# A change to a kernel

A Trainium2 kernel in Tile. Each change is traced through the code before it is run; then its result is given, and at the end why.

## The inputs

From the reference program:

~~~python
D_MODEL = 1024
BATCH = 1
SEQ = 512
DEPTH = 2
ATT_HEADS = 8
ATT_KV_HEADS = 2
ATT_HEAD_DIM = 64
ATT_GROUP = ATT_HEADS // ATT_KV_HEADS
WINDOW = 128
ATT_BLOCK = 128
ROPE_DIM = ATT_HEAD_DIM // 4
ROPE_THETA = 500000.0
M_HEADS = 4
M_QK_DIM = 64
M_V_DIM = 128
M_CHUNK = 64
D_FF = 4 * D_MODEL
EPS = 1e-6
ATT_Q_W = ATT_HEADS * ATT_HEAD_DIM
ATT_KV_W = ATT_KV_HEADS * ATT_HEAD_DIM
M_QK_W = M_HEADS * M_QK_DIM
M_V_W = M_HEADS * M_V_DIM
IN_WIDTHS = (ATT_Q_W, ATT_KV_W, ATT_KV_W, M_QK_W, M_QK_W, M_V_W, M_V_W, 2 * M_HEADS, 2 * D_MODEL)
D_IN = sum(IN_WIDTHS)
kernel_name = "hybrid_swa_mlstm_gated_block"
_drawn_inputs = setup_inputs
def setup_inputs(seed: int = 0) -> dict:
    key = jax.random.key(seed)
    ks = jax.random.split(key, 16)
    nrm = jax.random.normal
    f32 = jnp.float32
    x = nrm(ks[0], (BATCH, SEQ, D_MODEL), f32)
    norm_mix = 1.0 + 0.02 * nrm(ks[1], (DEPTH, D_MODEL), f32)
    w_in = nrm(ks[2], (DEPTH, D_MODEL, D_IN), f32) * D_MODEL ** -0.5
    att_q_norm = 1.0 + 0.02 * nrm(ks[3], (DEPTH, ATT_HEAD_DIM), f32)
    att_k_norm = 1.0 + 0.02 * nrm(ks[4], (DEPTH, ATT_HEAD_DIM), f32)
    att_sinks = 0.5 * nrm(ks[5], (DEPTH, ATT_HEADS), f32)
    i_bias = -1.0 + 0.1 * nrm(ks[6], (DEPTH, M_HEADS), f32)
    f_bias = 3.0 + 0.5 * nrm(ks[7], (DEPTH, M_HEADS), f32)
    m_gate_bias = jnp.concatenate([i_bias, f_bias], axis=-1)
    m_head_norm = 1.0 + 0.02 * nrm(ks[8], (DEPTH, M_V_W), f32)
    w_att_branch = nrm(ks[9], (DEPTH, ATT_Q_W, D_MODEL), f32) * ATT_Q_W ** -0.5
    w_m_branch = nrm(ks[10], (DEPTH, M_V_W, D_MODEL), f32) * M_V_W ** -0.5
    w_out = nrm(ks[11], (DEPTH, D_MODEL, D_MODEL), f32) * D_MODEL ** -0.5
    norm_ffn = 1.0 + 0.02 * nrm(ks[12], (DEPTH, D_MODEL), f32)
    w_ff1 = nrm(ks[13], (DEPTH, D_MODEL, D_FF), f32) * D_MODEL ** -0.5
    w_ff2 = nrm(ks[14], (DEPTH, D_FF, D_MODEL), f32) * D_FF ** -0.5
    return {"x": x, "norm_mix": norm_mix, "w_in": w_in, "att_q_norm": att_q_norm,
            "att_k_norm": att_k_norm, "att_sinks": att_sinks, "m_gate_bias": m_gate_bias,
            "m_head_norm": m_head_norm, "w_att_branch": w_att_branch, "w_m_branch": w_m_branch,
            "w_out": w_out, "norm_ffn": norm_ffn, "w_ff1": w_ff1, "w_ff2": w_ff2}
def setup_inputs(seed=0):
    import zlib
    import numpy as np
    out = dict(_drawn_inputs(seed))
    spreads = {}
    factors = {'norm_mix': 3.077,
     'att_q_norm': 8.0,
     'att_k_norm': 8.0,
     'att_sinks': 33.714,
     'm_head_norm': 7.728}
    for name, (base, spread) in spreads.items():
        noise = np.random.default_rng([zlib.crc32(name.encode()), seed]).standard_normal(out[name].shape)
        drawn = base * np.exp(spread * noise) if base else spread * noise
        out[name] = __import__('jax').numpy.asarray(drawn.astype(out[name].dtype))
    for name, factor in factors.items():
        out[name] = (out[name] * factor).astype(out[name].dtype)
    return out
~~~

## The kernel

This version passes the check below.

~~~python
from contextlib import ExitStack
import concourse.bass as bass
import concourse.tile as tile
from concourse import mybir
from concourse._compat import with_exitstack
from concourse.masks import make_identity
F32 = mybir.dt.float32
F32R = mybir.dt.float32r
I32 = mybir.dt.int32
AF = mybir.ActivationFunctionType
ALU = mybir.AluOpType
AX = mybir.AxisListType
P = 128
T = 512
NB = T // P
D = 1024
KT = D // P
DFF = 4096
DEPTH = 2
EPS = 1e-6
HQ, HKV, HD = 8, 2, 64
MH, MQK, MV = 4, 64, 128
ROPE = 16
C_Q, C_K, C_V, C_QM, C_VM, C_OM, C_IF, C_G = 0, 512, 640, 768, 1280, 1792, 2304, 2312
NEG = -1.0e30
@with_exitstack
def hybrid_kernel(ctx, tc, x, norm_mix, w_in, att_q_norm, att_k_norm, att_sinks, m_gate_bias,
                  m_head_norm, w_att_branch, w_m_branch, w_out, norm_ffn, w_ff1, w_ff2,
                  rope_cos, rope_sin, out):
    nc = tc.nc
    ve, sc, gp, pe = nc.vector, nc.scalar, nc.gpsimd, nc.tensor
    const = ctx.enter_context(tc.tile_pool(name="const", bufs=1))
    wraw = ctx.enter_context(tc.tile_pool(name="wraw", bufs=4))
    wsp = ctx.enter_context(tc.tile_pool(name="wsp", bufs=4))
    act = ctx.enter_context(tc.tile_pool(name="act", bufs=40))
    tmp = ctx.enter_context(tc.tile_pool(name="tmp", bufs=16))
    sgp = ctx.enter_context(tc.tile_pool(name="sgp", bufs=2))
    mid = ctx.enter_context(tc.tile_pool(name="mid", bufs=1))
    small = ctx.enter_context(tc.tile_pool(name="small", bufs=3))
    psum = ctx.enter_context(tc.tile_pool(name="psum", bufs=6, space=bass.MemoryType.PSUM))
    paux = ctx.enter_context(tc.tile_pool(name="paux", bufs=2, space=bass.MemoryType.PSUM))
    uid = [0]
    def nm(s):
        uid[0] += 1
        return f"{s}_{uid[0]}"
    def slot(dt=F32, shape=(P, T)):
        return act.tile(list(shape), dt, tag="a", name=nm("a"))
    def quad():
        return sgp.tile([P, 4, T], F32, tag="sg", name=nm("sg"))
    def temp(dt=F32):
        return tmp.tile([P, T], dt, tag="t", name=nm("t"))
    def bank(shape=(P, T)):
        return psum.tile(list(shape), F32, tag="mm", name=nm("mm"))
    def aux(shape=(P, T)):
        return paux.tile(list(shape), F32, tag="aux", name=nm("aux"))
    def sm(shape, tag, bufs=None):
        return small.tile(list(shape), F32, tag=tag, name=nm(tag), bufs=bufs)
    def f32(ap):
        return ap.bitcast(F32)
    ident = const.tile([P, P], F32, name="ident")
    make_identity(nc, ident)
    ones = const.tile([P, P], F32, name="ones")
    gp.memset(ones, 1.0)
    tri_u = const.tile([P, P], F32, name="tri_u")
    tri_l = const.tile([P, P], F32, name="tri_l")
    gp.affine_select(out=tri_u, in_=ones, compare_op=ALU.is_ge, fill=0.0, base=0,
                     pattern=[[1, P]], channel_multiplier=-1)
    gp.affine_select(out=tri_l, in_=ones, compare_op=ALU.is_ge, fill=0.0, base=0,
                     pattern=[[-1, P]], channel_multiplier=1)
    neg = const.tile([MH, P], F32, name="neg")
    gp.memset(neg, NEG)
    sel = const.tile([MH, MH, P], F32, name="sel")
    gp.affine_select(out=sel, in_=ones[:MH, 0:1].unsqueeze(2).to_broadcast([MH, MH, P]),
                     compare_op=ALU.is_equal, fill=0.0, base=0,
                     pattern=[[-1, MH], [0, P]], channel_multiplier=1)
    grow = const.tile([40, P], F32, name="grow")
    for l in range(DEPTH):
        nc.gpsimd.dma_start(grow[8 * l:8 * l + 8, :], norm_mix[l].rearrange("(k p) -> k p", p=P))
        nc.gpsimd.dma_start(grow[16 + 8 * l:24 + 8 * l, :], norm_ffn[l].rearrange("(k p) -> k p", p=P))
        nc.gpsimd.dma_start(grow[32 + 4 * l:36 + 4 * l, :], m_head_norm[l].rearrange("(k p) -> k p", p=P))
    gps = aux([P, 40])
    pe.transpose(gps, grow, ident[:40, :40])
    gcol = const.tile([P, 40], F32, name="gcol")
    ve.tensor_copy(gcol, gps)
    def g_mix(l, k):
        return gcol[:, 8 * l + k:8 * l + k + 1]
    def g_ffn(l, k):
        return gcol[:, 16 + 8 * l + k:17 + 8 * l + k]
    def g_head(l, k):
        return gcol[:, 32 + 4 * l + k:33 + 4 * l + k]
    cosx = const.tile([P, NB, ROPE], F32, name="cosx")
    sinx = const.tile([P, NB, ROPE], F32, name="sinx")
    nc.gpsimd.dma_start(cosx, rope_cos.rearrange("(b p) r -> p b r", p=P))
    nc.gpsimd.dma_start(sinx, rope_sin.rearrange("(b p) r -> p b r", p=P))
    gq = const.tile([P, DEPTH, HD], F32, name="gq")
    gk = const.tile([P, DEPTH, HD], F32, name="gk")
    sinks = const.tile([P, DEPTH, HQ], F32, name="sinks")
    gbias = const.tile([P, DEPTH, 2 * MH], F32, name="gbias")
    for dst, src in ((gq, att_q_norm), (gk, att_k_norm), (sinks, att_sinks), (gbias, m_gate_bias)):
        nc.gpsimd.dma_start(dst, src.partition_broadcast(P))
    gqs = const.tile([P, DEPTH, HD], F32, name="gqs")
    ve.tensor_scalar(gqs, gq, HD ** -0.5, None, op0=ALU.mult)
    def chunk(src, width=T):
        with tc.high_priority():
            raw = wraw.tile([P, T], F32, tag="w", name=nm("w"))
            off = 0
            for s in src:
                n = s.shape[1]
                nc.sync.dma_start(raw[:, off:off + n], s)
                off += n
            wh = wsp.tile([P, T], F32R, tag="wh", name=nm("wh"))
            wl = wsp.tile([P, T], F32R, tag="wl", name=nm("wl"))
            sc.activation(wh[:, :off], raw[:, :off], AF.Copy)
            ve.tensor_tensor(wl[:, :off], raw[:, :off], f32(wh[:, :off]), op=ALU.subtract)
        return wh, wl
    def split(src, scale=None, get=lambda: slot(F32R)):
        h, lo = get(), get()
        if scale is None:
            sc.activation(h, src, AF.Copy)
            ve.tensor_tensor(lo, src, f32(h), op=ALU.subtract)
        else:
            sc.activation(h, src, AF.Copy, scale=scale)
            ve.scalar_tensor_tensor(lo, src, scale, f32(h), op0=ALU.mult, op1=ALU.subtract)
        return h, lo
    def mm3(ps, sh, sl, mh, ml, first, last):
        pe.matmul(ps, sh, mh, start=first, stop=False)
        pe.matmul(ps, sh, ml, start=False, stop=False)
        pe.matmul(ps, sl, mh, start=False, stop=last)
    def feat_group(acts, srcs, evac):
        n = len(acts)
        ps = [bank() for _ in range(4)]
        for k in range(n):
            wh, wl = chunk(srcs(k))
            ah, al = acts[k]
            for m in range(4):
                c = slice(m * P, (m + 1) * P)
                mm3(ps[m], wh[:, c], wl[:, c], ah, al, k == 0, k == n - 1)
        with tc.high_priority():
            for m in range(4):
                evac(m, ps[m])
    def tok_group(acts, srcs, evac, width=T):
        n = len(acts)
        ps = [bank() for _ in range(4)]
        for k in range(n):
            wh, wl = chunk(srcs(k))
            ah, al = acts[k]
            for b in range(NB):
                c = slice(b * P, (b + 1) * P)
                mm3(ps[b][:, :width], ah[:, c], al[:, c], wh[:, :width], wl[:, :width],
                    k == 0, k == n - 1)
        with tc.high_priority():
            for b in range(NB):
                evac(b, ps[b][:, :width])
    def rsqrt(dst, v, tag):
        shape = list(v.shape)
        t = sm(shape, tag + "t")
        sc.activation(t, v, AF.Ln)
        sc.activation(dst, t, AF.Exp, scale=-0.5)
        t2 = sm(shape, tag + "u")
        ve.tensor_tensor(t2, dst, dst, op=ALU.mult)
        ve.tensor_tensor(t2, t2, v, op=ALU.mult)
        ve.tensor_scalar(t2, t2, -0.5, 1.5, op0=ALU.mult, op1=ALU.add)
        ve.tensor_tensor(dst, dst, t2, op=ALU.mult)
    class Norm:
        def __init__(self, gain):
            self.gain, self.acts, self.acc = gain, [], None
        def add(self, k, xt):
            self.acts.append(split(xt, self.gain(k)))
            sq = temp()
            sc.activation(sq, xt, AF.Square)
            if self.acc is None:
                self.acc = sq
            else:
                ve.tensor_tensor(self.acc, self.acc, sq, op=ALU.add)
        def finish(self):
            ps = aux([P, NB])
            for b in range(NB):
                pe.matmul(ps[:, b:b + 1], self.acc[:, b * P:(b + 1) * P], ones[:, 0:1],
                          start=True, stop=True)
            v = sm([P, NB], "nv")
            ve.tensor_scalar(v, ps, 1.0 / D, EPS, op0=ALU.mult, op1=ALU.add)
            col = sm([P, NB], "ncol")
            rsqrt(col, v, "nr")
            dg = temp()
            for b in range(NB):
                ve.tensor_scalar(dg[:, b * P:(b + 1) * P], ident, col[:, b:b + 1], None, op0=ALU.mult)
            pb = aux()
            pe.matmul(pb, ones, dg, start=True, stop=True)
            row = temp()
            sc.activation(row, pb, AF.Copy)
            return col, row
    xT = [const.tile([P, T], F32, name=f"xT{k}") for k in range(KT)]
    norm = Norm(lambda k: g_mix(0, k))
    for k2 in range(KT // 2):
        xin = [temp() for _ in range(2)]
        for i in range(2):
            k = 2 * k2 + i
            nc.scalar.dma_start(xin[i].rearrange("p (b c) -> p b c", b=NB),
                                x[0, :, k * P:(k + 1) * P].rearrange("(b p) c -> p b c", p=P))
        for i in range(2):
            k = 2 * k2 + i
            ps = aux()
            for b in range(NB):
                pe.transpose(ps[:, b * P:(b + 1) * P], xin[i][:, b * P:(b + 1) * P], ident)
            ve.tensor_copy(xT[k], ps)
            norm.add(k, xT[k])
    for l in range(DEPTH):
        W = w_in[l]
        def wcols(c0, n):
            return lambda k: [W[k * P:(k + 1) * P, c0:c0 + n]]
        acts = norm.acts
        col_row = [None]
        def inv():
            if col_row[0] is None:
                col_row[0] = norm.finish()
            return col_row[0]
        q_tok = [temp() for _ in range(NB)]
        kvi = mid.tile([P, NB, 264], F32, tag="kvi", name=nm("kvi"))
        def ev_q(b, ps):
            sc.activation(q_tok[b], ps, AF.Copy, scale=inv()[0][:, b:b + 1])
        def ev_kv(b, ps):
            sc.activation(kvi[:, b, :], ps, AF.Copy, scale=inv()[0][:, b:b + 1])
        tok_group(acts, wcols(C_Q, 512), ev_q)
        tok_group(acts, lambda k: [W[k * P:(k + 1) * P, C_K:C_K + 256],
                                   W[k * P:(k + 1) * P, C_IF:C_IF + 8]], ev_kv, width=264)
        col, row = inv()
        ig = sm([P, NB, MH], "ig", 1)
        fg = sm([P, NB, MH], "fg", 1)
        ve.tensor_tensor(ig, kvi[:, :, 256:260],
                         gbias[:, l:l + 1, 0:MH].to_broadcast([P, NB, MH]), op=ALU.add)
        ve.tensor_tensor(fg, kvi[:, :, 260:264],
                         gbias[:, l:l + 1, MH:].to_broadcast([P, NB, MH]), op=ALU.add)
        fa = sm([P, NB, MH], "fa", 1)
        ve.scalar_tensor_tensor(fa, fg, -1.0, fg, op0=ALU.mult, op1=ALU.min)
        sc.activation(fa, fa, AF.Exp)
        fw = sm([P, NB, MH], "fw", 1)
        ve.tensor_scalar(fw, fa, 1.0, None, op0=ALU.add)
        fr = sm([P, NB, MH], "fr", 1)
        ve.tensor_scalar(fr, fw, -1.0, None, op0=ALU.add)
        ve.tensor_tensor(fr, fa, fr, op=ALU.subtract)
        fl = sm([P, NB, MH], "fl", 1)
        sc.activation(fl, fw, AF.Ln)
        ve.tensor_tensor(fl, fl, fr, op=ALU.add)
        lf = sm([P, NB, MH], "lf", 1)
        ve.scalar_tensor_tensor(lf, fg, 0.0, fl, op0=ALU.min, op1=ALU.subtract)
        bps = aux([P, 3 * NB * MH])
        pe.matmul(bps[:, 0:16], tri_u, lf.rearrange("p b h -> p (b h)"), start=True, stop=True)
        pe.matmul(bps[:, 16:32], ones, lf.rearrange("p b h -> p (b h)"), start=True, stop=True)
        for b in range(NB):
            pe.matmul(bps[:MH, 32 + b:33 + b], lf[:, b, :], ones[:, 0:1], start=True, stop=True)
        bl = sm([P, 2, NB, MH], "bl", 1)
        ve.tensor_copy(bl.rearrange("p a b h -> p (a b h)"), bps[:, 0:32])
        gr = sm([MH, NB], "gr", 1)
        ve.tensor_copy(gr, bps[:MH, 32:36])
        acol = sm([P, NB, MH], "acol", 1)
        ve.tensor_tensor(acol, ig, bl[:, 0], op=ALU.subtract)
        bias = sm([P, NB, NB, MH], "bias", 1)
        for s in range(NB):
            ve.tensor_copy(bias[:, s, s, :], acol[:, s, :])
            for t in range(s + 1, NB):
                ve.tensor_tensor(bias[:, s, t, :], bias[:, s, t - 1, :], bl[:, 1, t - 1, :], op=ALU.add)
        aps = aux([MH, T])
        for b in range(NB):
            pe.transpose(aps[:, b * P:(b + 1) * P], acol[:, b, :], ident)
        cm = mid.tile([MH, T], F32, tag="cm", name=nm("cm"))
        mp = sm([MH, NB], "mp", 1)
        ve.memset(mp, 0.0)
        for b in range(NB):
            s_ = slice(b * P, (b + 1) * P)
            ve.tensor_tensor_scan(cm[:, s_], aps[:, s_], neg, mp[:, b:b + 1],
                                  op0=ALU.max, op1=ALU.max)
            if b + 1 < NB:
                ve.tensor_tensor(mp[:, b + 1:b + 2], cm[:, (b + 1) * P - 1:(b + 1) * P],
                                 gr[:, b:b + 1], op=ALU.add)
        cps = aux([P, NB * MH])
        for b in range(NB):
            pe.transpose(cps[:, b * MH:(b + 1) * MH], cm[:, b * P:(b + 1) * P], ident[:MH, :MH])
        em = sm([P, NB, MH], "em", 1)
        ve.tensor_tensor(em.rearrange("p b h -> p (b h)"), cps,
                         bl[:, 0].rearrange("p b h -> p (b h)"), op=ALU.add)
        sc.activation(em, em, AF.Exp, scale=-1.0)
        ssq = sm([P, NB, 10], "ssq", 1)
        for b in range(NB):
            sq = temp()
            gp.tensor_tensor(sq, q_tok[b], q_tok[b], op=ALU.mult)
            ve.tensor_reduce(ssq[:, b, 0:8], sq.rearrange("p (h d) -> p h d", d=HD), axis=AX.X, op=ALU.add)
        sqk = temp()
        gp.tensor_tensor(sqk.rearrange("p (b c) -> p b c", b=NB), kvi[:, :, 0:128], kvi[:, :, 0:128],
                         op=ALU.mult)
        ve.tensor_reduce(ssq[:, :, 8:10], sqk.rearrange("p (b h d) -> p b h d", b=NB, d=HD),
                         axis=AX.X, op=ALU.add)
        ve.tensor_scalar(ssq, ssq, 1.0 / HD, EPS, op0=ALU.mult, op1=ALU.add)
        rqk = sm([P, NB, 10], "rqk", 1)
        rsqrt(rqk, ssq, "rq")
        kT = mid.tile([P, 2, HKV, (NB + 1) * P], F32R, tag="mid10", name=nm("kT"))
        kTh, kTl = kT[:, 0], kT[:, 1]
        ve.memset(f32(kT[:, :, :, 0:P]), 0.0)
        v2 = mid.tile([P, 2, NB * HKV, 2, HD], F32R, tag="mid8", name=nm("v2"))
        vh, vl = v2[:, 0], v2[:, 1]
        for b in range(NB):
            v3 = kvi[:, b, 128:256].rearrange("p (h d) -> p h d", d=HD)
            bs = slice(b * HKV, (b + 1) * HKV)
            for i in range(2):
                sc.activation(vh[:, bs, i, :], v3, AF.Copy)
                ve.tensor_tensor(vl[:, bs, i, :], v3, f32(vh[:, bs, i, :]), op=ALU.subtract)
        def rope(n, xv, b, nh):
            r0 = 0 if nh == HQ else 8
            ve.tensor_tensor(xv, xv, rqk[:, b, r0:r0 + nh].unsqueeze(2).to_broadcast([P, nh, HD]), op=ALU.mult)
            g = gqs if nh == HQ else gk
            ve.tensor_tensor(xv, xv, g[:, l:l + 1, :].to_broadcast([P, nh, HD]), op=ALU.mult)
            t1 = sm([P, nh, ROPE], f"rp{nh}")
            t2 = sm([P, nh, ROPE], f"rq{nh}")
            gp.tensor_tensor(t1, xv[:, :, 0:ROPE], cosx[:, b:b + 1, :].to_broadcast([P, nh, ROPE]), op=ALU.mult)
            gp.tensor_tensor(t2[:, :, 0:8], xv[:, :, 8:16],
                             sinx[:, b:b + 1, 0:8].to_broadcast([P, nh, 8]), op=ALU.mult)
            gp.tensor_tensor(t2[:, :, 8:16], xv[:, :, 0:8],
                             sinx[:, b:b + 1, 8:16].to_broadcast([P, nh, 8]), op=ALU.mult)
            gp.tensor_tensor(xv[:, :, 0:ROPE], t1, t2, op=ALU.add)
        att_acts = [(slot(F32R), slot(F32R)) for _ in range(4)]
        def att_prep(b):
            kv3 = kvi[:, b, 0:128].rearrange("p (h d) -> p h d", d=HD)
            rope("k", kv3, b, HKV)
            ks = temp(F32R)
            ks5 = ks.rearrange("p (a h i d) -> p a h i d", a=2, h=HKV, i=2)
            for i in range(2):
                sc.activation(ks5[:, 0, :, i, :], kv3, AF.Copy)
                ve.tensor_tensor(ks5[:, 1, :, i, :], kv3, f32(ks5[:, 0, :, i, :]), op=ALU.subtract)
            ps = aux()
            for i in range(4):
                pe.transpose(ps[:, i * P:(i + 1) * P], f32(ks[:, i * P:(i + 1) * P]), ident)
            p3 = ps.rearrange("p (a h t) -> p a h t", a=2, h=HKV)
            sc.activation(kTh[:, :, (b + 1) * P:(b + 2) * P], p3[:, 0], AF.Copy)
            sc.activation(kTl[:, :, (b + 1) * P:(b + 2) * P], p3[:, 1], AF.Copy)
            q3 = q_tok[b].rearrange("p (h d) -> p h d", d=HD)
            rope("q", q3, b, HQ)
            qT = []
            for j in range(2):
                qs = temp(F32R)
                qs4 = qs.rearrange("p (h i d) -> p h i d", h=4, i=2)
                sc.activation(qs4[:, :, 0, :], q3[:, 4 * j:4 * j + 4, :], AF.Copy)
                ve.tensor_tensor(qs4[:, :, 1, :], q3[:, 4 * j:4 * j + 4, :], f32(qs4[:, :, 0, :]),
                                 op=ALU.subtract)
                ps = aux()
                for i in range(4):
                    pe.transpose(ps[:, i * P:(i + 1) * P], f32(qs[:, i * P:(i + 1) * P]), ident)
                t = temp(F32R)
                sc.activation(t, ps, AF.Copy)
                qT.append(t)
            return qT
        tri_i = tri_l.bitcast(I32)
        def att_block(b, qT):
            sp = [temp() for _ in range(2)]
            for hp in range(4):
                kv = hp // 2
                ps = aux()
                for i in range(2):
                    h = 2 * hp + i
                    lhs = qT[h // 4][:, (h % 4) * P:(h % 4 + 1) * P]
                    o = ps[:, i * 2 * P:(i + 1) * 2 * P]
                    pe.matmul(o, lhs, kTh[:, kv, b * P:(b + 2) * P], start=True, stop=False)
                    pe.matmul(o, lhs, kTl[:, kv, b * P:(b + 2) * P], start=False, stop=True)
                p4 = ps.rearrange("p (h w k) -> p h w k", h=2, w=2)
                dst = sp[kv][:, (hp % 2) * 2 * P:(hp % 2 + 1) * 2 * P].rearrange("p (h k) -> p h k", h=2)
                if b == 0:
                    ve.memset(dst, NEG)
                else:
                    sc.activation(dst, p4[:, :, 0, :], AF.Copy)
                ve.copy_predicated(dst, tri_i.unsqueeze(1).to_broadcast([P, 2, P]), p4[:, :, 1, :])
            for kv in range(HKV):
                s3 = sp[kv].rearrange("p (h k) -> p h k", h=4)
                m = sm([P, 4], "m")
                ve.tensor_reduce(m, s3, axis=AX.X, op=ALU.max)
                ve.tensor_tensor(m, m, sinks[:, l, 4 * kv:4 * kv + 4], op=ALU.max)
                ve.tensor_tensor(s3, s3, m.unsqueeze(2).to_broadcast([P, 4, P]), op=ALU.subtract)
                es = sm([P, 4], "es")
                ve.tensor_tensor(es, sinks[:, l, 4 * kv:4 * kv + 4], m, op=ALU.subtract)
                sc.activation(sp[kv], sp[kv], AF.Exp)
                sc.activation(es, es, AF.Exp)
                den = sm([P, 4], "den")
                ve.tensor_reduce(den, s3, axis=AX.X, op=ALU.add)
                ve.tensor_tensor(den, den, es, op=ALU.add)
                ve.reciprocal(den, den)
                ve.tensor_tensor(s3, s3, den.unsqueeze(2).to_broadcast([P, 4, P]), op=ALU.mult)
                pt = aux()
                for i in range(4):
                    pe.transpose(pt[:, i * P:(i + 1) * P], sp[kv][:, i * P:(i + 1) * P], ident)
                own = temp()
                parts = []
                if b == 0:
                    parts.append((pt, b))
                else:
                    ve.tensor_tensor(own.rearrange("p (h k) -> p h k", h=4),
                                     pt.rearrange("p (h k) -> p h k", h=4),
                                     tri_u.unsqueeze(1).to_broadcast([P, 4, P]), op=ALU.mult)
                    prev = temp()
                    ve.tensor_tensor(prev, pt, own, op=ALU.subtract)
                    parts += [(own, b), (prev, b - 1)]
                po = aux()
                for n, (src, kb) in enumerate(parts):
                    ph, pl = split(src, get=lambda: temp(F32R))
                    vhb = vh[:, kb * HKV + kv].rearrange("p i d -> p (i d)")
                    vlb = vl[:, kb * HKV + kv].rearrange("p i d -> p (i d)")
                    mm3(po, vhb, vlb, ph, pl, n == 0, n == len(parts) - 1)
                p4 = po.rearrange("p (j i t) -> p j i t", j=2, i=2)
                for i in range(2):
                    r = slice(64 * i, 64 * i + 64)
                    for j in range(2):
                        dh, dl = (a[r, b * P:(b + 1) * P] for a in att_acts[2 * kv + j])
                        sc.activation(dh, p4[r, j, i, :], AF.Copy)
                        ve.tensor_tensor(dl, p4[r, j, i, :], f32(dh), op=ALU.subtract)
        for b in range(NB):
            att_block(b, att_prep(b))
        qk_m = [None] * 4
        def ev_qk(m, ps):
            t = temp()
            ve.tensor_tensor(t, ps, row, op=ALU.mult)
            qk_m[m] = split(t, MQK ** -0.5) if m < 2 else split(t)
        feat_group(acts, wcols(C_QM, 512), ev_qk)
        def gate(g):
            sg = quad()
            def ev(m, ps):
                ve.tensor_tensor(sg[:, m, :], ps, row, op=ALU.mult)
            feat_group(acts, wcols(C_G + 512 * g, 512), ev)
            sc.activation(sg, sg, AF.Sigmoid)
            return sg
        sga = [gate(0), gate(1)]
        vm = mid.tile([P, NB, MH, MV + 1], F32, tag="mid10", name=nm("vm"))
        gp.memset(vm[:, :, :, MV:], 1.0)
        def ev_v(b, ps):
            sc.activation(vm[:, b, :, 0:MV], ps.rearrange("p (h v) -> p h v", h=MH), AF.Copy,
                          scale=col[:, b:b + 1])
        tok_group(acts, wcols(C_VM, 512), ev_v)
        hma = mid.tile([P, NB, T], F32, tag="mid8", name=nm("hm"))
        hm = [hma[:, b, :] for b in range(NB)]
        hss = sm([P, NB, MH], "hss", 1)
        for h in range(MH):
            r = slice(64 * (h % 2), 64 * (h % 2) + 64)
            qh, ql = qk_m[h // 2]
            kh, kl = qk_m[2 + h // 2]
            pb = aux()
            pe.matmul(pb, sel[:, h, :], cm, start=True, stop=True)
            cmb = temp()
            sc.activation(cmb, pb, AF.Copy)
            ws = []
            for s in range(NB):
                n = (NB - s) * P
                e = temp()
                ve.tensor_scalar(e[:, 0:P], cmb[:, s * P:(s + 1) * P], bias[:, s, s, h:h + 1], None, op0=ALU.max)
                sc.activation(e[:, 0:P], e[:, 0:P], AF.Exp, scale=-1.0, bias=bias[:, s, s, h:h + 1])
                for t in range(s + 1, NB):
                    eb = e[:, (t - s) * P:(t - s + 1) * P]
                    sc.activation(eb, cmb[:, t * P:(t + 1) * P], AF.Exp, scale=-1.0,
                                  bias=bias[:, s, t, h:h + 1])
                gp.affine_select(out=e[:, 0:P], in_=e[:, 0:P], compare_op=ALU.is_ge, fill=0.0,
                                 base=0, pattern=[[1, P]], channel_multiplier=-1)
                ps = aux()
                ks = slice(s * P, (s + 1) * P)
                mm3(ps[:, :n], kh[r, ks], kl[r, ks], qh[r, s * P:], ql[r, s * P:], True, True)
                ve.tensor_tensor(e[:, :n], e[:, :n], ps[:, :n], op=ALU.mult)
                ws.append(e)
            for t in range(NB):
                ps = aux([P, MV + 1])
                for s in range(t + 1):
                    pe.matmul(ps, ws[s][:, (t - s) * P:(t - s + 1) * P], vm[:, s, h, :],
                              start=s == 0, stop=s == t)
                dn = sm([P, 1], "dn")
                ve.scalar_tensor_tensor(dn, ps[:, MV:], -1.0, em[:, t, h:h + 1], op0=ALU.mult, op1=ALU.max)
                ve.tensor_tensor(dn, ps[:, MV:], dn, op=ALU.max)
                ve.reciprocal(dn, dn)
                hs = hm[t][:, h * MV:(h + 1) * MV]
                sc.activation(hs, ps[:, :MV], AF.Copy, scale=dn)
                sc.activation(ps[:, :MV], hs, AF.Square, accum_out=hss[:, t, h:h + 1])
        ve.tensor_scalar(hss, hss, 1.0 / MV, EPS, op0=ALU.mult, op1=ALU.add)
        hr = sm([P, NB, MH], "hr", 1)
        rsqrt(hr, hss, "hq")
        for t in range(NB):
            h3 = hm[t].rearrange("p (h v) -> p h v", h=MH)
            ve.tensor_tensor(h3, h3, hr[:, t, :].unsqueeze(2).to_broadcast([P, MH, MV]), op=ALU.mult)
        prod = [None] * KT
        for g in range(2):
            def ev_a(m, ps, g=g):
                prod[4 * g + m] = slot()
                ve.tensor_tensor(prod[4 * g + m], sga[g][:, m, :], ps, op=ALU.mult)
            feat_group(att_acts, lambda k, g=g: [w_att_branch[l, k * P:(k + 1) * P, 512 * g:512 * g + 512]],
                       ev_a)
        sgm = [gate(2), gate(3)]
        def ev_o(b, ps):
            so = temp()
            sc.activation(so, ps, AF.Sigmoid, scale=col[:, b:b + 1])
            ve.tensor_tensor(hm[b], hm[b], so, op=ALU.mult)
        tok_group(acts, wcols(C_OM, 512), ev_o)
        hmT = []
        for f in range(MH):
            ps = aux()
            for b in range(NB):
                pe.transpose(ps[:, b * P:(b + 1) * P], hm[b][:, f * P:(f + 1) * P], ident)
            hmT.append(split(ps, g_head(l, f)))
        mixed = [None] * KT
        for g in range(2):
            def ev_m(m, ps, g=g):
                i = 4 * g + m
                ve.tensor_tensor(sgm[g][:, m, :], sgm[g][:, m, :], ps, op=ALU.mult)
                ve.tensor_tensor(prod[i], prod[i], sgm[g][:, m, :], op=ALU.add)
                mixed[i] = split(prod[i])
            feat_group(hmT, lambda k, g=g: [w_m_branch[l, k * P:(k + 1) * P, 512 * g:512 * g + 512]], ev_m)
        norm = Norm(lambda k, l=l: g_ffn(l, k))
        for g in range(2):
            def ev_x(m, ps, g=g):
                k = 4 * g + m
                ve.tensor_tensor(xT[k], xT[k], ps, op=ALU.add)
                norm.add(k, xT[k])
            feat_group(mixed, lambda k, g=g: [w_out[l, k * P:(k + 1) * P, 512 * g:512 * g + 512]], ev_x)
        final = l == DEPTH - 1
        if final:
            xtok = [[slot() for _ in range(2)] for _ in range(NB)]
            for b in range(NB):
                for g in range(2):
                    ps = aux()
                    for m in range(4):
                        pe.transpose(ps[:, m * P:(m + 1) * P], xT[4 * g + m][:, b * P:(b + 1) * P], ident)
                    sc.activation(xtok[b][g], ps, AF.Copy)
        acts = norm.acts
        rowf = [None]
        nnorm = None if final else Norm(lambda k, l=l: g_mix(l + 1, k))
        for part in range(4):
            u = [None] * 8
            for g in range(2):
                def ev_u(m, ps, g=g):
                    if rowf[0] is None:
                        rowf[0] = norm.finish()[1]
                    r_ = temp()
                    ve.scalar_tensor_tensor(r_, ps, 0.0, rowf[0], op0=ALU.max, op1=ALU.mult)
                    sc.activation(r_, r_, AF.Square)
                    u[4 * g + m] = split(r_)
                c0 = 1024 * part + 512 * g
                feat_group(acts, lambda k, c0=c0: [w_ff1[l, k * P:(k + 1) * P, c0:c0 + 512]], ev_u)
            for g in range(2):
                def src(k, g=g):
                    r0 = 1024 * part + k * P
                    return [w_ff2[l, r0:r0 + P, 512 * g:512 * g + 512]]
                if final:
                    def ev_f(b, ps, g=g):
                        ve.tensor_tensor(xtok[b][g], xtok[b][g], ps, op=ALU.add)
                        if part == 3:
                            nc.sync.dma_start(out[0, b * P:(b + 1) * P, 512 * g:512 * g + 512], xtok[b][g])
                    tok_group(u, src, ev_f)
                else:
                    def ev_y(m, ps, g=g):
                        k = 4 * g + m
                        ve.tensor_tensor(xT[k], xT[k], ps, op=ALU.add)
                        if part == 3:
                            nnorm.add(k, xT[k])
                    feat_group(u, src, ev_y)
        norm = nnorm
_INS = ['x', 'norm_mix', 'w_in', 'att_q_norm', 'att_k_norm', 'att_sinks', 'm_gate_bias', 'm_head_norm',
        'w_att_branch', 'w_m_branch', 'w_out', 'norm_ffn', 'w_ff1', 'w_ff2']
_OUTS = [((1, T, D), 'float32')]
def _rope_tables():
    import numpy as _np
    pos = _np.arange(T, dtype=_np.float32)
    inv_freq = _np.float32(500000.0) ** (-_np.arange(0, ROPE, 2, dtype=_np.float32) / _np.float32(ROPE))
    ang = pos[:, None] * inv_freq[None, :].astype(_np.float32)
    c, s = _np.cos(ang), _np.sin(ang)
    return (_np.concatenate([c, c], 1).astype(_np.float32),
            _np.concatenate([-s, s], 1).astype(_np.float32))
def kernel(**inputs):
    import numpy as _np
    import concourse.bacc as _bacc
    import concourse.tile as _tile
    from concourse import mybir as _mybir
    from concourse.bass_utils import run_bass_kernel_spmd as _run
    nc = _bacc.Bacc("TRN2", target_bir_lowering=False, num_devices=1)
    arrays, args = {}, []
    given = {name: _np.ascontiguousarray(inputs[name]) for name in _INS}
    given["rope_cos"], given["rope_sin"] = _rope_tables()
    for name, a in given.items():
        arrays[f"in_{name}_dram"] = a
        args.append(nc.dram_tensor(f"in_{name}_dram", a.shape, _mybir.dt.from_np(a.dtype), kind="ExternalInput").ap())
    for i, (shape, dtype) in enumerate(_OUTS):
        dt = _mybir.dt.from_np(_np.dtype(dtype))
        args.append(nc.dram_tensor(f"out_{i}_dram", shape, dt, kind="ExternalOutput").ap())
    with _tile.TileContext(nc) as tc:
        hybrid_kernel(tc, *args)
    r = _run(nc, [arrays], core_ids=[0])
    return r.results[0]["out_0_dram"]
~~~

## The check

Each version is built for the chip and then run in the instruction-level simulator with its race detector on. The run must end, and the outputs must be finite and agree with the reference within bounds. A version can fail by a data race, a semaphore race, a deadlock, NaN or inf, wrong values, a read of memory that it has not written, or a refusal by the build. The simulator fills memory that was never written with NaN and refuses most reads of bytes that still belong to an earlier tile. Tile gives a tile its slot at its first write; tiles of one tag take their slots in the order in which the code first writes them, while other ready work may be reordered; a deadlock over slots is found when the kernel is built.

## Change 1, to the kernel above

~~~diff
--- before.py
+++ after.py
@@ -32,7 +32,7 @@
     const = ctx.enter_context(tc.tile_pool(name="const", bufs=1))
     wraw = ctx.enter_context(tc.tile_pool(name="wraw", bufs=4))
     wsp = ctx.enter_context(tc.tile_pool(name="wsp", bufs=4))
-    act = ctx.enter_context(tc.tile_pool(name="act", bufs=40))
+    act = ctx.enter_context(tc.tile_pool(name="act", bufs=38))
     tmp = ctx.enter_context(tc.tile_pool(name="tmp", bufs=16))
     sgp = ctx.enter_context(tc.tile_pool(name="sgp", bufs=2))
     mid = ctx.enter_context(tc.tile_pool(name="mid", bufs=1))
@@ -412,7 +412,7 @@
             att_block(b, att_prep(b))
         qk_m = [None] * 4
         def ev_qk(m, ps):
-            t = temp()
+            t = tmp.tile([P, T], F32, tag="ev", name=nm("ev"), bufs=2)
             ve.tensor_tensor(t, ps, row, op=ALU.mult)
             qk_m[m] = split(t, MQK ** -0.5) if m < 2 else split(t)
         feat_group(acts, wcols(C_QM, 512), ev_qk)
~~~

### Trace

1. The diff, in order.
 - Hunk 1: pool `act` goes from `bufs=40` to `bufs=38`. Its only tag is "a", handed out by `slot`; each slot is [128, 512] of 4 bytes, 2048 bytes per partition.
 - Hunk 2: in `ev_qk`, `t` leaves tag "t" of `tmp` (16 slots) for a new tag "ev" with `bufs=2`, same shape and dtype F32. No PSUM bank or index changes.

2. Space. Tag "a" loses 2 × 2048 = 4096 bytes per partition. Tag "ev" gains 2 × 2048 = 4096. The sum is unchanged to the byte, so the new version fits where the old one did.

3. Can the two "ev" slots block? `ev_qk` runs for m = 0..3. `ve.tensor_tensor(t, ps, row, op=ALU.mult)` writes t, and `split` reads it twice: `sc.activation(h, src, AF.Copy...)` and the subtract into `lo`. Trip m = 2 reuses the slot of m = 0, whose last reader is the `lo` write of trip 0. That write needs only its own "a" slots. VectorE reads one PSUM operand (`ps`) and `row` from SBUF, writing SBUF, which is legal. Every column of t is written before the reads. This hunk closes, provided that the "a" slots for `qk_m` exist, counted next.

4. "a" slots in the first half of a layer. `norm.acts` holds 8 pairs = 16, read until `tok_group(acts, wcols(C_OM, 512), ev_o)`. `att_acts` holds 4 pairs = 8, so 24. `qk_m` holds 4 pairs = 8, so 32. `prod` then wants 8: six slots are free of 38, and the last two wait for a `qk_m` or `att_acts` release. The readers of `qk_m` are the `mm3` calls of the head loop, which read nothing of `prod` and use `aux` banks rather than "mm" banks. These two slots therefore do come back.

5. Second half of the mixer. `hmT` takes 8 beside `prod` 8; `acts` is finished after C_OM and `att_acts` after the branch product. `mixed` takes 16: 8 + 8 + 16 = 32. Then the ffn `norm.add` takes 16 while `mixed` is still read by `feat_group(mixed, ...)`: 32 again. All fit in 38.

6. Feed-forward of layer 0 (`final` false). `acts` 16 and `u` 8 pairs = 16 make 32. In part 3 `nnorm.add` takes 16 while `u` holds 16; `acts` has had its last read by then, in the part 3 `w_ff1` product. That is 32. Layer 0 passes with 38.

7. Feed-forward of layer 1 (`final` true). `xtok = [[slot() for _ in range(2)] for _ in range(NB)]` makes 4 × 2 = 8 tiles, first written by `sc.activation(xtok[b][g], ps, AF.Copy)`, ahead of `u` in code order. Each stays live to part 3, where `ve.tensor_tensor(xtok[b][g], xtok[b][g], ps, op=ALU.add)` and the output DMA are its last uses. `acts` holds 16, read by `feat_group(acts, ...)` in every part up to part 3. So 24 slots are held through parts 0 to 2, leaving 38 − 24 = 14.

8. Part 0 by hand. g = 0: `ev_u` for m = 0..3 makes `u[0]`..`u[3]`, each `split(r_)` two slots: 8, total 32. g = 1: m = 0, 1, 2 make `u[4]`..`u[6]`: 6, total 38. m = 3 needs two more for `u[7]`, and none is free.

9. Can anything be released then? `u[0]` is read by both `tok_group(u, src, ev_f)` calls, g = 0 and g = 1. Each accumulates k = 0..7 in four banks, and k = 7 reads `u[7]`. Could `u[0]` finish before `u[7]` is written? Its last reader is k = 0 of the g = 1 call. With 6 "mm" banks, g = 0 holds four until its k = 7 product and `ev_f`; g = 1 needs four more and can get only two. So the remaining k = 0 matmuls for g = 1 wait for g = 0's banks, which wait for `u[7]`. `acts` is needed by part 1, whose "u" tiles come after `u[7]` in the tag's order, and `xtok` waits on `ev_f`. Every holder waits on `u[7]`, and `u[7]` waits on a holder. The former 40 equals 16 + 8 + 16 exactly.

10. Weighing. The "ev" tag and the space sum close. The slot shortage in part 0 of the last layer does not depend on timing: 40 tiles must be live together against 38 slots. It should be met when the schedule is built, as a deadlock over slots, before any value is computed.

Verdict before the run: it deadlocks (chance of passing: 3 in 100).

### Result

The version deadlocked.

~~~text
DeadlockException: Deadlock detected!
Tile a_2186_10041 (needed by I-10043, InstActivation from kernel.py::119) is waiting for a slot of tag 'a' of pool 'act' (bufs=38); all of that tag's slots are held by a_2032_9402, a_2033_9403, a_2035_9409, a_2036_9410, a_2038_9417, a_2039_9418, a_2041_9425, a_2042_9426, a_2072_9581, a_2073_9582, a_2075_9589, a_2076_9590, a_2078_9597, a_2079_9598, a_2081_9605, a_2082_9606, a_2084_9612, a_2085_9613, a_2086_9614, a_2087_9615, a_2088_9616, a_2089_9617, a_2090_9618, a_2091_9619, a_2137_9844, a_2138_9845, a_2140_9851, a_2141_9852, a_2143_9858, a_2144_9859, a_2146_9865, a_2147_9866, a_2177_10020, a_ [cut]
Tile wh_2230_10257 (needed by I-10259, InstActivation from kernel.py::113) is waiting for a slot of tag 'wh' of pool 'wsp' (bufs=4); all of that tag's slots are held by wh_2214_10177, wh_2221_10203, wh_2224_10221, wh_2227_10239.
Tile mm_2218_10199 (needed by I-10213, InstMatmult from kernel.py::126) is waiting for a slot of tag 'mm' of pool 'psum' (bufs=6); all of that tag's slots are held by mm_2188_10045, mm_2189_10046, mm_2190_10047, mm_2191_10048, mm_2216_10197, mm_2217_10198.
Tile w_2241_10327 (needed by I-10328, InstDMACopy from kernel.py::109) is waiting for a slot of tag 'w' of pool 'wraw' (bufs=4); all of that tag's slots are held by w_2229_10255, w_2232_10273, w_2235_10291, w_2238_10309.
If the tiles on a line above must be live at the same time, raise bufs= for their tag or give some of them another tag.
  line 582, in kernel: with _tile.TileContext(nc) as tc:
~~~

## Trying a fix

Steps 7 to 9 found it: `a_2186` is the first half of `u[7]`, `a_2084` to `a_2091` are `xtok`, and `mm_2218` is the g = 1 bank shortage; the holder list is cut. Two long-lived tiles must leave tag "a"; "ev" is idle then and costs no space.

~~~diff
--- before.py
+++ after.py
@@ -513,5 +513,6 @@
         final = l == DEPTH - 1
         if final:
-            xtok = [[slot() for _ in range(2)] for _ in range(NB)]
+            xtok = [[tmp.tile([P, T], F32, tag="ev", name=nm("ev"), bufs=2) if b == 0 else slot()
+                     for _ in range(2)] for b in range(NB)]
             for b in range(NB):
                 for g in range(2):
~~~

Tag "a" now holds 16 `acts`, 6 `xtok` and 16 `u` tiles, exactly 38. The two `xtok[0]` tiles take the "ev" slots, whose last earlier use is `split` in layer 1's `ev_qk`, and nothing asks for "ev" afterwards. Shape, dtype and space are unchanged. The remaining risk is zero slack in the last feed-forward, but the passing version had the same with 40, and later parts reuse `u` slots in the same order. Chance of passing: 94 in 100.

The patched version passed the check.

The run confirms that the build no longer deadlocks and the values agree; the patched version was not run on a chip. The patch cures the fault and keeps both hunks. It gives up the separateness of "ev", which now also holds `xtok[0]`, and leaves tag "a" without slack. The two "sg" slots of `sgp`, idle in the last feed-forward, could likely hold all eight `xtok` tiles instead; that was not run.

## Why change 1 failed

The deciding rule is in the check's statement and the message: a tile waits for a slot of its tag, and a cycle of such waits fails the build. Before the change, `bufs=40` met the peak of the last feed-forward with no slot to spare, and that exact count alone protected these lines. The waits on "wh" and "w" are weight prefetch piled up behind the cycle.

On a chip. The build stops while the instructions are being ordered, so no program exists and nothing reaches a chip.

The trace in hindsight. The forecast was right, and steps 7 to 9 decided it. Those steps hold, and the six "mm" holders bear out the bank reasoning of step 9. The listed holders belong to layer 1's feed-forward, so the earlier phases of steps 4 to 6 did get their slots. The patched version keeps `bufs=38` and the "ev" tag with two slots, so step 3 is borne out too: that tag does not block.

To carry over. When a tag's `bufs` is lowered, count the tiles that must be live together at every phase, including branches taken only in the last layer. Follow each holder's last reader through the PSUM banks it needs before counting its slot as freed.
